# A change to a kernel

A Trainium2 kernel in Tile for eight cores. Each change is traced through the code before it is run; then its result is given, and at the end why.

## The inputs

From the reference program:

~~~python
D_MODEL = 1024
BATCH = 1
SEQ = 2048
DEPTH = 1
N_MEM = 256
GRID_W = 64
HEAD_DIM = 128
D_MIX = 2 * D_MODEL
A_WIDTH = D_MIX // 2
A_HEADS = A_WIDTH // HEAD_DIM
A_KV_HEADS = A_HEADS // 4
A_GROUP = A_HEADS // A_KV_HEADS
A_KV_WIDTH = A_KV_HEADS * HEAD_DIM
Q_BLOCK = 128
ROPE_AXIS_DIM = HEAD_DIM // 2
ROPE_THETA = 10000.0
B_WIDTH = D_MIX // 4
B_HEADS = B_WIDTH // HEAD_DIM
B_QKV_WIDTH = 3 * B_WIDTH
N_DIR = 2
CONV_K = 5
CHUNK = 64
M_WIDTH = D_MIX // 4
M_HEADS = M_WIDTH // HEAD_DIM
IN_WIDTHS = (A_WIDTH, A_KV_WIDTH, A_KV_WIDTH, B_QKV_WIDTH, N_DIR * B_HEADS, N_DIR * B_HEADS, M_WIDTH, D_MIX)
IN_WIDTH = A_WIDTH + 2 * A_KV_WIDTH + B_QKV_WIDTH + 2 * N_DIR * B_HEADS + M_WIDTH + D_MIX
EPS = 1e-6
kernel_name = "hybrid_parallel_axialgqa_gdeltanet_memxattn"
_drawn_inputs = setup_float32
def setup_float32(seed: int = 0) -> dict:
    key = jax.random.key(0)
    ks = jax.random.split(key, 16)
    f32 = jnp.float32
    nrm = lambda k, shp: jax.random.normal(k, shp, f32)
    dt = jnp.exp(jax.random.uniform(ks[8], (DEPTH, N_DIR, B_HEADS), f32, np.log(1e-3), np.log(1e-1)))
    return {
        "x": nrm(ks[0], (BATCH, SEQ, D_MODEL)),
        "mem": nrm(ks[1], (BATCH, N_MEM, D_MODEL)),
        "norm_pre_w": 1.0 + 0.02 * nrm(ks[2], (DEPTH, D_MODEL)),
        "w_in": nrm(ks[3], (DEPTH, D_MODEL, IN_WIDTH)) * D_MODEL ** -0.5,
        "q_norm_w": 1.0 + 0.02 * nrm(ks[4], (DEPTH, HEAD_DIM)),
        "k_norm_w": 1.0 + 0.02 * nrm(ks[5], (DEPTH, HEAD_DIM)),
        "conv_w": nrm(ks[6], (DEPTH, CONV_K, B_QKV_WIDTH)) * CONV_K ** -0.5,
        "a_log": jnp.log(jax.random.uniform(ks[7], (DEPTH, N_DIR, B_HEADS), f32, 1.0, 16.0)),
        "dt_bias": dt + jnp.log(-jnp.expm1(-dt)),
        "delta_norm_w": 1.0 + 0.02 * nrm(ks[9], (DEPTH, HEAD_DIM)),
        "mem_norm_w": 1.0 + 0.02 * nrm(ks[10], (DEPTH, D_MODEL)),
        "w_mem_kv": nrm(ks[11], (DEPTH, D_MODEL, 2 * M_WIDTH)) * D_MODEL ** -0.5,
        "w_out": nrm(ks[12], (DEPTH, D_MIX, D_MODEL)) * D_MIX ** -0.5,
        "norm_post_w": 1.0 + 0.02 * nrm(ks[13], (DEPTH, D_MODEL)),
    }
def setup_float32(seed=0):
    import zlib
    import numpy as np
    out = dict(_drawn_inputs(seed))
    spreads = {}
    factors = {'q_norm_w': 8.0,
     'k_norm_w': 8.0,
     'delta_norm_w': 3.708,
     'mem_norm_w': 8.0,
     'norm_post_w': 3.878}
    for name, (base, spread) in spreads.items():
        noise = np.random.default_rng([zlib.crc32(name.encode()), seed]).standard_normal(out[name].shape)
        drawn = base * np.exp(spread * noise) if base else spread * noise
        out[name] = __import__('jax').numpy.asarray(drawn.astype(out[name].dtype))
    for name, factor in factors.items():
        out[name] = (out[name] * factor).astype(out[name].dtype)
    return out
def setup_inputs():
    return {k: jnp.asarray(v).astype(jnp.bfloat16) for k, v in setup_float32(0).items()}
~~~

## The kernel

This version passes the check below.

~~~python
import math
import ml_dtypes
import numpy as np
import concourse.bass as bass
from concourse import mybir
BF = mybir.dt.bfloat16
F32 = mybir.dt.float32
U16 = mybir.dt.uint16
ACT = mybir.ActivationFunctionType
ALU = mybir.AluOpType
AX = mybir.AxisListType
PSUM = bass.MemoryType.PSUM
GROUP = [list(range(8))]
S = 2048
D = 1024
TOK = 256
NT = 16
EPS = 1e-6
ALL = ("core_a", "core_b", "hbm")
C_MNEG, C_ID, C_BD, C_M5, C_M5T, C_M6T, C_INC = (128 * i for i in range(7))
C_IST = 896
C_MST = 928
C_ROT = 1088
C_SEL = 1216
C_D = 1232
C_W = 1234
def input_shard_spec():
    return {
        "x": (None, ALL, None),
        "w_mem_kv": (None, None, ALL),
        "a_log": (None, "hbm", ("core_a", "core_b")),
        "dt_bias": (None, "hbm", ("core_a", "core_b")),
    }
def _dir_table():
    tab = np.zeros((2, 128, C_W), np.float32)
    r = np.arange(128)
    for d in range(2):
        t = tab[d]
        row, col = r[:, None], r[None, :]
        before = (row < col) if d == 0 else (row > col)
        upto = before | (row == col)
        t[:, C_MNEG : C_MNEG + 128] = np.where(upto, 0.0, -30000.0)
        t[:, C_ID : C_ID + 128] = np.eye(128)
        t[:, C_BD : C_BD + 128] = (row // 32) == (col // 32)
        after = (row > col) if d == 0 else (row < col)
        def lev(l):
            return after & ((row >> l) != (col >> l)) & ((row >> (l + 1)) == (col >> (l + 1)))
        t[:, C_M5 : C_M5 + 128] = lev(5)
        t[:, C_M5T : C_M5T + 128] = lev(5).T
        t[:, C_M6T : C_M6T + 128] = lev(6).T
        t[:, C_INC : C_INC + 128] = upto
        for p in range(128):
            t[p, C_IST + p % 32] = 1.0
        for l in range(5):
            m = lev(l)[:32, :32]
            t[:, C_MST + 32 * l : C_MST + 32 * (l + 1)] = np.tile(m, (4, 1))
        for i in range(128):
            q = (i % 64) // 32
            if q == 0:
                t[i + 32, C_ROT + i] = -1.0
            else:
                t[i - 32, C_ROT + i] = 1.0
        for p in range(64):
            t[p, C_SEL + p // 4] = 1.0
        t[:, C_D] = d
        t[:, C_D + 1] = 1 - d
    return tab.reshape(256, C_W).astype(ml_dtypes.bfloat16)
def _rope_table():
    inv = 10000.0 ** (-np.arange(0, 64, 2, dtype=np.float64) / 64)
    tok = np.arange(S)
    ang = np.zeros((128, S))
    for d in range(128):
        pos = tok // 64 if d < 64 else tok % 64
        ang[d] = pos * inv[d % 32]
    out = np.zeros((8, 128, 2, TOK), np.float32)
    for c in range(8):
        a = ang[:, c * TOK : (c + 1) * TOK]
        out[c, :, 0] = np.cos(a)
        out[c, :, 1] = np.sin(a)
    return out.reshape(1024, 2 * TOK)
def kernel(tc, ins, outs):
    nc = tc.nc
    out = outs[0]
    pe, ve, sc, gp, sy = nc.tensor, nc.vector, nc.scalar, nc.gpsimd, nc.sync
    lowp = nc.allow_low_precision(reason="bf16 operands, fp32 accumulation")
    lowp.__enter__()
    x, mem, w_in = ins["x"], ins["mem"], ins["w_in"]
    dirt = nc.inline_tensor(_dir_table(), name="dirtab")
    ropet = nc.inline_tensor(_rope_table(), name="ropetab")
    pid_s = sy.partition_id()
    dir_a = sc.partition_id() % 2
    import contextlib
    es = contextlib.ExitStack()
    P = es.enter_context(tc.tile_pool(name="main", bufs=1))
    W = es.enter_context(tc.tile_pool(name="wts", bufs=5))
    T2 = es.enter_context(tc.tile_pool(name="tmp2", bufs=2))
    T1 = es.enter_context(tc.tile_pool(name="tmp1", bufs=1))
    T3 = es.enter_context(tc.tile_pool(name="tmp3", bufs=3))
    PS = es.enter_context(tc.tile_pool(name="ps", bufs=2, space=PSUM))
    PT1 = es.enter_context(tc.tile_pool(name="pt1", bufs=1, space=PSUM))
    pd_open = tc.tile_pool(name="pd", bufs=2, space=PSUM)
    PD = pd_open.__enter__()
    def behind(inst, others):
        for o in others:
            tc.add_manual_dep(
                inst.ins, o.ins.name, mybir.DependencyInfo(mybir.DependencyClass.NoSync, mybir.DependencyReason.DATA), reason="activation table order"
            )
        return inst
    early_ln, silus, late_ln, sends, mids, soft = [], [], [], [], [], []
    def acc(name="s"):
        return PS.tile([128, 1024], F32, name=name, tag="s")
    def after(inst, other):
        tc.add_manual_dep(inst.ins, other.ins.name, mybir.DependencyInfo(mybir.DependencyClass.Sync, mybir.DependencyReason.DATA), reason="load behind exchange")
    def wload(col, tick=None):
        t = W.tile([128, 8, 512], BF, name="w", tag="w")
        ld = sy.dma_start(out=t[:], in_=w_in[0].rearrange("(k p) c -> p k c", p=128)[:, :, col : col + 512])
        if tick is not None:
            after(ld, tick)
        return t
    sc.preload_act_table_set("natural_log_exp_and_others")
    xt = P.tile([128, 2, D], BF, name="xt", tag="xt4")
    for t in range(2):
        sy.dma_start(out=xt[:, t, :], in_=x[0, t * 128 : (t + 1) * 128, :])
    cb = P.tile([128, C_W], BF, name="cb")
    sy.dma_start(out=cb[:], in_=dirt[bass.ds((pid_s % 2) * 128, 128), :])
    vec = P.tile([128, 64], BF, name="vec")
    V_PRE, V_MEM, V_Q, V_K, V_DN, V_AL, V_DT, V_CW = 0, 8, 16, 17, 18, 19, 20, 24
    sc.dma_start(out=vec[:, V_PRE : V_PRE + 8], in_=ins["norm_pre_w"][0].rearrange("(k p) -> p k", p=128))
    wab = P.tile([128, 8, 16], BF, name="wab")
    sc.dma_start(out=wab[:], in_=w_in[0].rearrange("(k p) c -> p k c", p=128)[:, :, 3072:3088])
    wq_b = wload(1536)
    sy.dma_start(out=vec[:, V_MEM : V_MEM + 8], in_=ins["mem_norm_w"][0].rearrange("(k p) -> p k", p=128))
    for nm, c in (("q_norm_w", V_Q), ("k_norm_w", V_K), ("delta_norm_w", V_DN)):
        sy.dma_start(out=vec[:, c : c + 1], in_=ins[nm][0].rearrange("(p o) -> p o", o=1))
    sy.dma_start(out=vec[:, V_AL : V_AL + 1], in_=ins["a_log"][0].to_broadcast([128, 1]))
    sy.dma_start(out=vec[:, V_DT : V_DT + 1], in_=ins["dt_bias"][0].to_broadcast([128, 1]))
    wk_b = wload(2048)
    wv_b = wload(2560)
    memt = P.tile([128, 2, D], BF, name="memt", tag="m4")
    sy.dma_start(out=memt[:], in_=mem[0].rearrange("(t p) d -> p t d", p=128))
    wm = P.tile([128, 8, 128], BF, name="wm", tag="w2")
    sy.dma_start(out=wm[:], in_=ins["w_mem_kv"][0].rearrange("(k p) c -> p k c", p=128))
    cwv = ins["conv_w"][0].rearrange("t (s c) -> s c t", s=3)
    for s in range(3):
        sy.dma_start(
            out=vec[:, V_CW + 5 * s : V_CW + 5 * (s + 1)],
            in_=cwv[s, bass.ds((pid_s // 2) * 128, 128), :],
        )
    rope = P.tile([128, 2, TOK], F32, name="rope", tag="r2")
    sy.dma_start(out=rope[:], in_=ropet[bass.ds(pid_s * 128, 128), :].rearrange("p (a b) -> p a b", a=2))
    w_kv = wload(1024)
    w_z = []
    vf = P.tile([128, 64], F32, name="vf")
    ident = cb[:, C_ID : C_ID + 128]
    ones_bf = P.tile([128, 128], BF, name="ones_bf")
    ve.memset(ones_bf[:], 1.0)
    ones_f = P.tile([128, 128], F32, name="ones_f")
    gp.memset(ones_f[:], 1.0)
    dflag = P.tile([128, 2], F32, name="dflag")
    incf = P.tile([128, 128], F32, name="incf")
    epst = P.tile([128, 1], F32, name="epst")
    gp.memset(epst[:], EPS)
    qkvp = P.tile([128, 3, S + 4], BF, name="qkvp", tag="q12")
    ve.memset(qkvp[:, :, 0:2], 0.0)
    ve.memset(qkvp[:, :, S + 2 : S + 4], 0.0)
    with tc.manual_schedule(engines={mybir.EngineType.PE}):
        warm = P.tile([128, 512], BF, name="warm", tag="h4")
        gp.memset(warm[:], 0.0)
        pwarm = acc("pwarm")
        for i in range(14):
            pe.matmul(pwarm[:, 0:512], lhsT=warm[:, 0:128], rhs=warm[:], start=True, stop=True)
        def norm_transpose(src, vcol, name):
            junk = T1.tile([128, D], BF, name="junk", tag="junk")
            ss = P.tile([128, 2], F32, name=name + "ss")
            for t in range(2):
                sc.activation(junk[:], src[:, t, :], ACT.Square, accum_out=ss[:, t : t + 1])
            rs = P.tile([128, 2], F32, name=name + "rs")
            sc.activation(rs[:], ss[:], ACT.Ln, scale=1.0 / D, bias=epst[:])
            early_ln.append(sc.activation(rs[:], rs[:], ACT.Exp, scale=-0.5))
            xs = P.tile([128, 2, D], BF, name=name + "xs", tag="xs4")
            for t in range(2):
                ve.tensor_scalar(out=xs[:, t, :], in0=src[:, t, :], scalar1=rs[:, t : t + 1], scalar2=None, op0=ALU.mult)
            ht = P.tile([128, 8, TOK], BF, name=name + "ht", tag="h4" if name == "x" else "mh4")
            for b in range(2):
                tr = PD.tile([128, 4, TOK], BF, name="trx", tag="d")
                for j in range(4):
                    for t in range(2):
                        k = b * 4 + j
                        pe.transpose(tr[:, j, t * 128 : (t + 1) * 128], xs[:, t, k * 128 : (k + 1) * 128], ident)
                for j in range(4):
                    k = b * 4 + j
                    if b == 0:
                        ve.tensor_scalar(out=ht[:, k, :], in0=tr[:, j, :], scalar1=vf[:, vcol + k : vcol + k + 1], scalar2=None, op0=ALU.mult)
                    else:
                        sc.activation(ht[:, k, :], tr[:, j, :], ACT.Copy, scale=vf[:, vcol + k : vcol + k + 1])
            return ht
        ve.tensor_copy(out=vf[:, 0:8], in_=vec[:, 0:8])
        hT = norm_transpose(xt, V_PRE, "x")
        def proj_T(ps, w, wc, start_col):
            for k in range(8):
                mm = pe.matmul(ps[:, start_col : start_col + TOK], lhsT=w[:, k, wc : wc + 128], rhs=hT[:, k, :], start=(k == 0), stop=(k == 7))
            return mm
        send1 = P.tile([128, 8, 768], BF, name="send1", tag="s12")
        sendab = P.tile([128, 8, 4], F32, name="sendab")
        pab = PD.tile([128, 32], F32, name="pab", tag="d")
        for t in range(2):
            for k in range(8):
                pe.matmul(pab[:, t * 16 : t * 16 + 16], lhsT=hT[:, k, t * 128 : (t + 1) * 128], rhs=wab[:, k, :], start=(k == 0), stop=(k == 7))
        for t in range(2):
            for ab in range(2):
                ve.tensor_copy(
                    out=sendab[:, :, t * 2 + ab].rearrange("p (h d) -> p h d", d=2),
                    in_=pab[:, t * 16 + ab * 8 : t * 16 + ab * 8 + 8].rearrange("p (d h) -> p h d", d=2),
                )
        abr = P.tile([128, 8, 4], F32, name="abr")
        with tc.collective(replica_groups=GROUP, shared_outs=[abr[:]], sems=1) as cc:
            (rsem,) = cc.sems
            i1 = cc.remote_dma_broadcast_einops(abr[:], sendab[:], remote_sem=rsem, rearrange="R p S f -> S p R f")
            cc.wait_inc(rsem, i1, acquire=[abr[:]])
        for s, wt in enumerate((wq_b, wk_b, wv_b)):
            ps = acc()
            for j in range(4):
                proj_T(ps, wt, j * 128, j * TOK)
            for hp in range(2):
                dst = send1[:, hp * 4 : hp * 4 + 4, s * TOK : (s + 1) * TOK].rearrange("p (h d) f -> p h d f", d=2)
                src = ps[:, hp * 512 : hp * 512 + 512].rearrange("p (h f) -> p h f", h=2).unsqueeze(2).to_broadcast([128, 2, 2, TOK])
                if hp == 0:
                    sc.copy(dst, src)
                else:
                    sends.append(ve.tensor_copy(out=dst, in_=src))
        ve.tensor_copy(out=vf[:, 16:21], in_=vec[:, 16:21])
        behind(ve.tensor_copy(out=vf[:, 24:39], in_=vec[:, 24:39]), sends)
        ve.tensor_copy(out=dflag[:], in_=cb[:, C_D : C_D + 2])
        ve.tensor_copy(out=incf[:], in_=cb[:, C_INC : C_INC + 128])
        with tc.collective(replica_groups=GROUP, shared_outs=[qkvp[:]], sems=1, stream=1) as cc:
            (rsem,) = cc.sems
            i2 = cc.remote_dma_broadcast_einops(
                qkvp[:, :, 2 : S + 2], send1[:].rearrange("p S (s f) -> p S s f", s=3), remote_sem=rsem, rearrange="R p S s f -> S p s (R f)"
            )
            cc.wait_inc(rsem, i2, acquire=[qkvp[:]])
        def rope_consts(vcol, scale, name):
            wv = vf[:, vcol : vcol + 1]
            cs = P.tile([128, TOK], BF, name=name + "c")
            ve.tensor_scalar(out=cs[:], in0=rope[:, 0, :], scalar1=wv, scalar2=scale, op0=ALU.mult, op1=ALU.mult)
            rt = P.tile([128, 128], BF, name=name + "r")
            ve.tensor_scalar(out=rt[:], in0=cb[:, C_ROT : C_ROT + 128], scalar1=wv, scalar2=None, op0=ALU.mult)
            sn = P.tile([128, TOK], BF, name=name + "s")
            ve.tensor_scalar(out=sn[:], in0=rope[:, 1, :], scalar1=scale, scalar2=None, op0=ALU.mult)
            return cs, sn, rt
        rk_c = rope_consts(V_K, 1.0, "rk")
        rq_c = rope_consts(V_Q, 128.0**-0.5, "rq")
        def rope_norm(ps, prt, pss, consts, dst, en):
            cs, sn, rt = consts
            raw = T2.tile([128, 512], BF, name="raw", tag="raw")
            (ve.tensor_copy if en is ve else sc.copy)(out=raw[:], in_=ps)
            sq = T2.tile([128, 512], BF, name="sq", tag="sq")
            sc.activation(sq[:], ps, ACT.Square)
            pe.matmul(prt, lhsT=rt[:], rhs=raw[:], start=True, stop=True)
            pe.matmul(pss, lhsT=ones_bf[:], rhs=sq[:], start=True, stop=True)
            rb = T2.tile([128, 512], F32, name="rsb", tag="rsb")
            behind(sc.activation(rb[:], pss, ACT.Ln, scale=1.0 / 128, bias=epst[:]), late_ln)
            ex = sc.activation(rb[:], rb[:], ACT.Exp, scale=-0.5)
            t1 = T2.tile([128, 512], F32, name="rt1", tag="rt1")
            v = lambda a: a.rearrange("p (h f) -> p h f", h=2)
            en.tensor_tensor(out=v(t1[:]), in0=v(raw[:]), in1=cs[:].unsqueeze(1).to_broadcast([128, 2, TOK]), op=ALU.mult)
            t2 = T1.tile([128, 512], F32, name="rt2", tag="junk")
            ve.tensor_tensor(out=v(t2[:]), in0=v(prt), in1=sn[:].unsqueeze(1).to_broadcast([128, 2, TOK]), op=ALU.mult)
            en.tensor_tensor(out=t1[:], in0=t1[:], in1=t2[:], op=ALU.add)
            en.tensor_tensor(out=dst, in0=t1[:], in1=rb[:], op=ALU.mult)
            return ex
        behind(ve.tensor_copy(out=vf[:, 8:16], in_=vec[:, 8:16]), sends[:2])
        mT = norm_transpose(memt, V_MEM, "m")
        send2 = T2.tile([128, 1280], BF, name="send2", tag="pp")
        pm = acc("pm")
        for t in range(2):
            for k in range(8):
                pe.matmul(pm[:, t * 128 : (t + 1) * 128], lhsT=mT[:, k, t * 128 : (t + 1) * 128], rhs=wm[:, k, :], start=(k == 0), stop=(k == 7))
        sc.copy(send2[:, 1024:1280], pm[:, 0:256])
        pk = acc("pk")
        for g in range(2):
            proj_T(pk, w_kv, g * 128, g * TOK)
        pv = acc("pv")
        for t in range(2):
            for k in range(8):
                pe.matmul(pv[:, t * 256 : (t + 1) * 256], lhsT=hT[:, k, t * 128 : (t + 1) * 128], rhs=w_kv[:, k, 256:512], start=(k == 0), stop=(k == 7))
        early_ln.append(rope_norm(pk[:, 0:512], pk[:, 512:1024], pv[:, 512:1024], rk_c, send2[:, 0:512], ve))
        sc.copy(send2[:, 512:1024], pv[:, 0:512])
        kv = P.tile([128, 8, 1280], BF, name="kv")
        with tc.collective(replica_groups=GROUP, shared_outs=[kv[:]], sems=1, stream=2) as cc:
            (rsem,) = cc.sems
            i1 = cc.remote_dma_broadcast_einops(kv[:], send2[:], remote_sem=rsem, repeat="R p f -> S p R f")
            cc.wait_inc(rsem, i1, acquire=[kv[:]])
        abf = abr[:].rearrange("p r (t a) -> p a (r t)", a=2)
        abo = P.tile([128, 2, 16], F32, name="abo")
        abt = P.tile([128, 2, 16], F32, name="abt")
        first = ve.tensor_scalar(out=abo[:], in0=abf, scalar1=dflag[:, 1:2], scalar2=None, op0=ALU.mult)
        behind(first, sends)
        first = ve.tensor_scalar(out=abt[:], in0=abf[:, :, ::-1], scalar1=dflag[:, 0:1], scalar2=None, op0=ALU.mult)
        behind(first, sends)
        ve.tensor_tensor(out=abo[:], in0=abo[:], in1=abt[:], op=ALU.add)
        spx = P.tile([128, 2, 16], F32, name="spx")
        ve.tensor_scalar(out=spx[:, 0, :], in0=abo[:, 0, :], scalar1=vf[:, V_DT : V_DT + 1], scalar2=None, op0=ALU.add)
        ve.tensor_scalar(out=spx[:, 1, :], in0=abo[:, 1, :], scalar1=-1.0, scalar2=None, op0=ALU.mult)
        spa = P.tile([128, 2, 16], F32, name="spa")
        sc.activation(spa[:], spx[:], ACT.Abs)
        sc.activation(spa[:], spa[:], ACT.Exp, scale=-1.0)
        early_ln.append(sc.activation(spa[:], spa[:], ACT.Ln, bias=1.0))
        ve.scalar_tensor_tensor(out=spa[:], in0=spx[:], scalar=0.0, in1=spa[:], op0=ALU.max, op1=ALU.add)
        eal = P.tile([128, 1], F32, name="eal")
        early_ln.append(sc.activation(eal[:], vf[:, V_AL : V_AL + 1], ACT.Exp))
        gt = P.tile([128, 16], F32, name="gt")
        ve.tensor_scalar(out=gt[:], in0=spa[:, 0, :], scalar1=eal[:], scalar2=-1.0, op0=ALU.mult, op1=ALU.mult)
        pg = PD.tile([128, 32], F32, name="pg", tag="d")
        pe.matmul(pg[:, 0:16], lhsT=incf[:], rhs=gt[:], start=True, stop=True)
        pe.matmul(pg[:, 16:32], lhsT=ones_f[:], rhs=gt[:], start=True, stop=True)
        gc = P.tile([128, 32], F32, name="gc")
        ve.tensor_copy(out=gc[:], in_=pg[:])
        dg = P.tile([128, 15, 128], BF, name="dg", tag="d4")
        gp.tensor_tensor(
            out=dg[:], in0=ident.unsqueeze(1).to_broadcast([128, 15, 128]), in1=vf[:, V_CW : V_CW + 15].unsqueeze(2).to_broadcast([128, 15, 128]), op=ALU.mult
        )
        qs = P.tile([128, 3, S], BF, name="qs", tag="s12")
        slot_off = [(dir_a * (15 - 2 * t) + t) * 128 for t in range(NT)]
        for t in range(NT):
            pc = PD.tile([128, 3, 128], F32, name="pc", tag="d")
            for s in range(3):
                for a in range(5):
                    lastc = pe.matmul(pc[:, s, :], lhsT=dg[:, s * 5 + a, :], rhs=qkvp[:, s, t * 128 + a : t * 128 + a + 128], start=(a == 0), stop=(a == 4))
            silus.append(behind(sc.activation(qs[:, :, bass.ds(slot_off[t], 128)], pc[:], ACT.Silu), early_ln))
        tick = silus[0]
        w_q = [wload(0, tick), wload(512, tick)]
        w_mq = wload(3088, tick)
        for i in range(4):
            w_z.append(wload(3600 + 512 * i, tick))
        w_o = []
        for i in range(4):
            t = W.tile([128, 4, D], BF, name="w", tag="w")
            sy.dma_start(out=t[:], in_=ins["w_out"][0, i * 512 : (i + 1) * 512, :].rearrange("(k p) c -> p k c", p=128))
            w_o.append(t)
        npw = P.tile([128, D], BF, name="npw")
        sy.dma_start(out=npw[:], in_=ins["norm_post_w"][0:1, :].to_broadcast([128, D]))
    late_ln.append(behind(sc.preload_act_table_set("natural_log_exp_and_others"), silus))
    lastg = lastc
    sqd = P.tile([128, 2, S], BF, name="sqd", tag="e8")
    pss = PD.tile([128, 32], F32, name="pss2", tag="d")
    behind(sc.activation(sqd[:, 1], qs[:, 1], ACT.Square), late_ln)
    ve.tensor_tensor(out=sqd[:, 0], in0=qs[:, 0], in1=qs[:, 0], op=ALU.mult)
    for s in (0, 1):
        for t in range(NT):
            c = s * 16 + t
            pe.matmul(pss[:, c : c + 1], lhsT=sqd[:, s, t * 128 : (t + 1) * 128], rhs=ones_bf[:, 0:1], start=True, stop=True)
    lnr = P.tile([128, 32], F32, name="lnr")
    behind(sc.activation(lnr[:], pss[:], ACT.Ln, bias=epst[:]), late_ln)
    ve.tensor_scalar(out=lnr[:], in0=lnr[:], scalar1=-0.5, scalar2=None, op0=ALU.mult)
    lnrq, lnrk = lnr[:, 0:16], lnr[:, 16:32]
    crr = P.tile([128, 3, 16], F32, name="crr")
    ve.tensor_tensor(out=crr[:, 0, :], in0=lnrk, in1=gc[:, 0:16], op=ALU.subtract)
    ve.scalar_tensor_tensor(out=crr[:, 1, :], in0=lnrq, scalar=-0.5 * math.log(128.0), in1=gc[:, 0:16], op0=ALU.add, op1=ALU.add)
    ve.tensor_tensor(out=crr[:, 2, :], in0=lnrk, in1=gc[:, 0:16], op=ALU.add)
    ve.tensor_tensor(out=crr[:, 2, :], in0=crr[:, 2, :], in1=spa[:, 1, :], op=ALU.subtract)
    scl = P.tile([128, 5, 16], F32, name="scl")
    ve.tensor_tensor(out=scl[:, 0, :], in0=crr[:, 0, :], in1=gc[:, 16:32], op=ALU.add)
    ve.tensor_copy(out=scl[:, 1:3, :], in_=crr[:, 1:3, :])
    ve.tensor_copy(out=scl[:, 3, :], in_=gc[:, 16:32])
    ve.tensor_scalar(out=scl[:, 4, :], in0=spa[:, 1, :], scalar1=-1.0, scalar2=None, op0=ALU.mult)
    sce = P.tile([128, 5, 16], F32, name="sce")
    mids.append(sc.activation(sce[:], scl[:], ACT.Exp))
    kt_s, r2_s, kb_s, dc_s, bv_s = (sce[:, i, :] for i in range(5))
    r2b = P.tile([128, 16], BF, name="r2b")
    ve.tensor_copy(out=r2b[:], in_=r2_s)
    rows = P.tile([128, 3, 16, 4], BF, name="rows")
    gp.memset(rows[:], 1.0)
    for i, o in ((0, 0), (1, 2), (2, 2)):
        ve.tensor_copy(out=rows[:, i, :, o], in_=crr[:, i, :])
        ve.tensor_tensor(out=rows[:, i, :, o + 1], in0=crr[:, i, :], in1=rows[:, i, :, o], op=ALU.subtract)
    prw = PD.tile([64, 3, 128], BF, name="prw", tag="d")
    for i in range(3):
        pe.transpose(prw[:, i, :], rows[:, i].rearrange("p t f -> p (t f)"), ident)
    r12 = P.tile([64, 256], BF, name="r12")
    ve.tensor_copy(out=r12[:], in_=prw[:, 1:3, :].rearrange("p a b -> p (a b)"))
    ltx = P.tile([64, 16, 128], BF, name="ltx", tag="d4")
    lt0 = P.tile([64, 128], BF, name="lt0")
    ve.tensor_copy(out=lt0[:], in_=prw[:, 0, :])
    for h in range(4):
        hs = slice(h * 4, h * 4 + 4)
        (ve, ve, ve, gp)[h].tensor_tensor(
            out=ltx[:, hs],
            in0=lt0[:].unsqueeze(1).to_broadcast([64, 4, 128]),
            in1=cb[0:64, C_SEL + h * 4 : C_SEL + h * 4 + 4].unsqueeze(2).to_broadcast([64, 4, 128]),
            op=ALU.mult,
        )
    mneg2 = cb[:, C_MNEG : C_MNEG + 128]
    E = P.tile([128, 16, 2, 128], BF, name="E", tag="e8")
    GE = P.tile([128, 16, 2, 128], BF, name="GE", tag="ge8")
    for tp in range(8):
        pe_t = PD.tile([128, 2, 2, 128], F32, name="pet", tag="d")
        for j in range(2):
            t = tp * 2 + j
            dst = pe_t[:, j].rearrange("p a b -> p (a b)")
            pe.matmul(dst, lhsT=ltx[:, t, :], rhs=r12[:], start=True, stop=False)
            pe.matmul(pe_t[:, j], lhsT=ident, rhs=mneg2.unsqueeze(1).to_broadcast([128, 2, 128]), start=False, stop=True)
        mids.append(sc.activation(E[:, tp * 2 : tp * 2 + 2], pe_t[:], ACT.Exp))
        pg_t = PD.tile([128, 2, 2, 128], F32, name="pgt", tag="d")
        for j in range(2):
            t = tp * 2 + j
            ts = slice(t * 128, (t + 1) * 128)
            pe.matmul(pg_t[:, j], lhsT=qs[:, 1, ts], rhs=qs[:, 0:2, ts], start=True, stop=True)
        ve.tensor_tensor(out=GE[:, tp * 2 : tp * 2 + 2], in0=pg_t[:], in1=E[:, tp * 2 : tp * 2 + 2], op=ALU.mult)
    qT = P.tile([128, 8, TOK], BF, name="qT")
    for hb in range(2):
        ps = acc("pq0")
        for j in range(4):
            proj_T(ps, w_q[hb], j * 128, j * TOK)
        ph = acc("pq1")
        for h in range(2):
            cs = slice(h * 512, h * 512 + 512)
            mids.append(rope_norm(ps[:, cs], ps[:, cs], ph[:, cs], rq_c, qT[:, hb * 4 + h * 2 : hb * 4 + h * 2 + 2, :].rearrange("p h f -> p (h f)"), gp))
    q12 = P.tile([128, 3, 16, 128], BF, name="q12", tag="q12")
    LTbd, qhT, uu = q12[:, 0], q12[:, 1], q12[:, 2]
    for h in range(2):
        ts = slice(h * 8, h * 8 + 8)
        ve.tensor_tensor(out=LTbd[:, ts], in0=GE[:, ts, 1, :], in1=cb[:, C_BD : C_BD + 128].unsqueeze(1).to_broadcast([128, 8, 128]), op=ALU.mult)
    mqT = P.tile([128, 4, TOK], BF, name="mqT", tag="w2")
    ps = acc("pmq")
    for j in range(4):
        proj_T(ps, w_mq, j * 128, j * TOK)
    sc.activation(mqT[:].rearrange("p h f -> p (h f)"), ps[:], ACT.Copy, scale=128.0**-0.5)
    mkT = P.tile([128, 4, 256], BF, name="mkT", tag="r2")
    ptr = PT1.tile([128, 4, 256], BF, name="ptm", tag="tr")
    for h in range(4):
        for mt in range(2):
            behind(pe.transpose(ptr[:, h, mt * 128 : (mt + 1) * 128], kv[:, h, 1024 + mt * 128 : 1024 + (mt + 1) * 128], ident), [lastg])
    ve.tensor_copy(out=mkT[:], in_=ptr[:])
    x3 = P.tile([128, 3, 16, 32], BF, name="x3", tag="xt4")
    Xst, XTs, Yn = x3[:, 0], x3[:, 1], x3[:, 2]
    Xbd = P.tile([128, 16, 128], BF, name="Xbd", tag="m4")
    XTb = P.tile([128, 16, 128], BF, name="XTb", tag="xs4")
    gp.tensor_copy(out=Xst, in_=cb[:, C_IST : C_IST + 32].unsqueeze(1).to_broadcast([128, 16, 32]))
    bd4 = cb[:, C_BD : C_BD + 128].rearrange("p (b c) -> p b c", b=4)
    def expand(dst, src, t0, n):
        for t in range(t0, t0 + n, n):
            ve.tensor_tensor(
                out=dst[:, t : t + n].rearrange("p t (b c) -> p t b c", b=4),
                in0=src[:, t : t + n].unsqueeze(2).to_broadcast([128, n, 4, 32]),
                in1=bd4.unsqueeze(1).to_broadcast([128, n, 4, 32]),
                op=ALU.mult,
            )
    for l in range(5):
        msk = cb[:, C_MST + 32 * l : C_MST + 32 * (l + 1)].bitcast(U16)
        for h in range(2):
            t0 = h * 8
            ts = slice(t0, t0 + 8)
            mb = msk.unsqueeze(1).to_broadcast([128, 8, 32])
            py = PD.tile([128, 8, 32], F32, name="py", tag="d")
            for t in range(t0, t0 + 8):
                pe.matmul(py[:, t - t0, :], lhsT=LTbd[:, t, :], rhs=Xst[:, t, :], start=True, stop=True)
            sc.activation(Yn[:, ts], py[:], ACT.Copy, scale=-1.0)
            if l == 0:
                ve.copy_predicated(Xst[:, ts], mb, Yn[:, ts])
            else:
                pz = PD.tile([128, 8, 32], F32, name="pz", tag="d")
                for t in range(t0, t0 + 8):
                    pe.matmul(pz[:, t - t0, :], lhsT=XTb[:, t, :], rhs=Yn[:, t, :], start=True, stop=True)
                ve.copy_predicated(Xst[:, ts], mb, pz[:])
            ve.transpose(XTs[:, ts].rearrange("p t c -> p (t c)"), Xst[:, ts].rearrange("p t c -> p (t c)"))
            expand(XTb, XTs, t0, 8)
            if l == 4:
                expand(Xbd, Xst, t0, 8)
    Y5 = P.tile([128, 16, 128], BF, name="Y5", tag="mh4")
    m5 = cb[:, C_M5 : C_M5 + 128].bitcast(U16).unsqueeze(1).to_broadcast([128, 4, 128])
    m5t = cb[:, C_M5T : C_M5T + 128].bitcast(U16).unsqueeze(1).to_broadcast([128, 4, 128])
    m6t = cb[:, C_M6T : C_M6T + 128].bitcast(U16).unsqueeze(1).to_broadcast([128, 4, 128])
    def grp():
        return PD.tile([128, 4, 128], F32, name="pgrp", tag="d")
    for lev in (5, 6):
        for q in range(4):
            ts = slice(q * 4, q * 4 + 4)
            py = grp()
            for j in range(4):
                pe.matmul(py[:, j, :], lhsT=GE[:, q * 4 + j, 1, :], rhs=Xbd[:, q * 4 + j, :], start=True, stop=True)
            sc.activation(Y5[:, ts], py[:], ACT.Copy, scale=-1.0)
            if lev == 5:
                pz = grp()
                for j in range(4):
                    pe.matmul(pz[:, j, :], lhsT=XTb[:, q * 4 + j, :], rhs=Y5[:, q * 4 + j, :], start=True, stop=True)
                ve.copy_predicated(Xbd[:, ts], m5, pz[:])
            pz = grp()
            for j in range(4):
                pe.matmul(pz[:, j, :], lhsT=Y5[:, q * 4 + j, :], rhs=XTb[:, q * 4 + j, :], start=True, stop=True)
            ve.copy_predicated(XTb[:, ts], m5t if lev == 5 else m6t, pz[:])
    kvb = P.tile([128, 2, 16, 128], BF, name="kvb", tag="e8")
    kbt, vbt = kvb[:, 0], kvb[:, 1]
    ktl = P.tile([128, 16, 128], BF, name="ktl", tag="d4")
    wT = P.tile([128, 16, 128], BF, name="wT", tag="m4")
    wtok = P.tile([128, 16, 128], BF, name="wtok", tag="mh4")
    MT = P.tile([128, 16, 128], BF, name="MT", tag="xt4")
    for q in range(4):
        ts = slice(q * 4, q * 4 + 4)
        ptr = PD.tile([128, 2, 4, 128], BF, name="ptr", tag="d")
        for j in range(4):
            t = q * 4 + j
            for s in range(2):
                pe.transpose(ptr[:, s, j, :], qs[:, 1 + s, t * 128 : (t + 1) * 128], ident)
        def bc(a):
            return a[:, ts].unsqueeze(2).to_broadcast([128, 4, 128])
        ve.tensor_tensor(out=kbt[:, ts], in0=ptr[:, 0], in1=bc(kb_s), op=ALU.mult)
        ve.tensor_tensor(out=ktl[:, ts], in0=ptr[:, 0], in1=bc(kt_s), op=ALU.mult)
        ve.tensor_tensor(out=vbt[:, ts], in0=ptr[:, 1], in1=bc(bv_s), op=ALU.mult)
        pq = grp()
        for j in range(4):
            t = q * 4 + j
            pe.matmul(pq[:, j, :], lhsT=r2b[:, t : t + 1].to_broadcast([128, 128]), rhs=ident, start=True, stop=True)
        ve.tensor_tensor(out=qhT[:, ts], in0=pq[:], in1=qs[:, 0, q * 512 : (q + 1) * 512].rearrange("p (a b) -> p a b", a=4), op=ALU.mult)
    for q in range(4):
        ts = slice(q * 4, q * 4 + 4)
        pu = grp()
        for j in range(4):
            t = q * 4 + j
            pe.matmul(pu[:, j, :], lhsT=XTb[:, t, :], rhs=vbt[:, t, :], start=True, stop=True)
        sc.copy(uu[:, ts], pu[:])
        pw = grp()
        for j in range(4):
            t = q * 4 + j
            pe.matmul(pw[:, j, :], lhsT=kbt[:, t, :], rhs=XTb[:, t, :], start=True, stop=True)
        sc.copy(wT[:, ts], pw[:])
        pw = grp()
        for j in range(4):
            t = q * 4 + j
            pe.matmul(pw[:, j, :], lhsT=XTb[:, t, :], rhs=kbt[:, t, :], start=True, stop=True)
        sc.copy(wtok[:, ts], pw[:])
        pw = grp()
        for j in range(4):
            t = q * 4 + j
            pe.matmul(pw[:, j, :], lhsT=wtok[:, t, :], rhs=ktl[:, t, :], start=True, stop=True)
        sc.activation(MT[:, ts], pw[:], ACT.Copy, scale=-1.0)
    send3 = P.tile([128, S], BF, name="send3", tag="e8")
    st_f = [P.tile([128, 128], F32, name=f"stf{i}") for i in range(2)]
    st = P.tile([128, 16, 128], BF, name="st", tag="mh4")
    gp.memset(st_f[0][:], 0.0)
    gp.memset(st[:, 0], 0.0)
    for t in range(NT):
        sf, sfn = st_f[t % 2], st_f[(t + 1) % 2]
        if t < NT - 1:
            p3 = PD.tile([128, 128], F32, name="p3", tag="d")
            pe.matmul(p3[:], lhsT=ktl[:, t, :], rhs=uu[:, t, :], start=True, stop=False)
            pe.matmul(p3[:], lhsT=MT[:, t, :], rhs=st[:, t], start=False, stop=True)
            dct = dc_s[:, t : t + 1]
            ve.scalar_tensor_tensor(out=st[:, t + 1], in0=sf[:], scalar=dct, in1=p3[:], op0=ALU.mult, op1=ALU.add)
            ve.scalar_tensor_tensor(out=sfn[:], in0=sf[:], scalar=dct, in1=p3[:], op0=ALU.mult, op1=ALU.add)
        if t % 4 == 3:
            ts = slice(t - 3, t + 1)
            p1 = grp()
            for j in range(4):
                pe.matmul(p1[:, j, :], lhsT=wT[:, t - 3 + j, :], rhs=st[:, t - 3 + j], start=True, stop=True)
            vn = T2.tile([128, 4, 128], BF, name="vn", tag="vn")
            ve.tensor_tensor(out=vn[:], in0=uu[:, ts], in1=p1[:], op=ALU.subtract)
            p2 = grp()
            for j in range(4):
                pe.matmul(p2[:, j, :], lhsT=st[:, t - 3 + j], rhs=qhT[:, t - 3 + j, :], start=True, stop=False)
                pe.matmul(p2[:, j, :], lhsT=vn[:, j], rhs=GE[:, t - 3 + j, 0, :], start=False, stop=True)
            for j in range(4):
                sc.copy(send3[:, bass.ds(slot_off[t - 3 + j], 128)], p2[:, j, :])
    rec3 = P.tile([128, 8, TOK], BF, name="rec3", tag="s12")
    with tc.collective(replica_groups=GROUP, shared_outs=[rec3[:]], sems=1) as cc:
        (rsem,) = cc.sems
        i1 = cc.remote_dma_broadcast_einops(rec3[:], send3[:].rearrange("p (S f) -> p S f", S=8), remote_sem=rsem, rearrange="R p S f -> S p R f")
        cc.wait_inc(rsem, i1, acquire=[rec3[:]])
    mixT = P.tile([128, 16, TOK], BF, name="mixT")
    pd_open.__exit__(None, None, None)
    PX = es.enter_context(tc.tile_pool(name="px", bufs=1, space=PSUM))
    def finish(po, rsum, blk0, qt):
        rinv = T2.tile([128, 4], F32, name="rinv", tag="rinv")
        ve.reciprocal(out=rinv[:], in_=rsum)
        rib = T2.tile([128, 4], BF, name="rib", tag="rib")
        ve.tensor_copy(out=rib[:], in_=rinv[:])
        pr = PT1.tile([128, 4, 128], F32, name="pr", tag="tr")
        for h in range(4):
            pe.matmul(pr[:, h, :], lhsT=rib[:, h : h + 1].to_broadcast([128, 128]), rhs=ident, start=True, stop=True)
        gt_ = T1.tile([128, 4, 128], F32, name="gtt", tag="junk")
        qsl = slice(qt * 128, (qt + 1) * 128)
        ve.tensor_tensor(out=gt_[:], in0=pr[:], in1=gz[:, blk0 : blk0 + 4, qsl], op=ALU.mult)
        ve.tensor_tensor(out=mixT[:, blk0 : blk0 + 4, qsl], in0=po[:], in1=gt_[:], op=ALU.mult)
    gz = P.tile([128, 16, TOK], BF, name="gz")
    def gate(b):
        ps = slot(f"z{b}")
        for j in range(4):
            proj_T(ps, w_z[b], j * 128, j * TOK)
        sc.copy(gz[:, 4 * b : 4 * b + 4, :].rearrange("p h f -> p (h f)"), ps[:])
        give(f"z{b}")
    def open_gates():
        for b in range(2):
            behind(sc.activation(gz[:, 8 * b : 8 * b + 8], gz[:, 8 * b : 8 * b + 8], ACT.Silu), mids)
        sc.preload_act_table_set("natural_log_exp_and_others")
    def recall_scores(qt):
        ps = slot(f"pm{qt}")
        for h in range(4):
            pe.matmul(ps[:, h * 256 : (h + 1) * 256], lhsT=mqT[:, h, qt * 128 : (qt + 1) * 128], rhs=mkT[:, h, :], start=True, stop=True)
        nm = T2.tile([128, 4], F32, name="nmm", tag="nmm")
        ve.tensor_reduce(out=nm[:], in_=ps[:].rearrange("p (h m) -> p h m", h=4), axis=AX.X, op=ALU.max, negate=True)
        return ps, nm
    def recall_weights(qt, ps, nm):
        rsum = T2.tile([128, 4], F32, name="rsm", tag="rsm")
        pmT = T1.tile([128, 2, 4, 128], BF, name="pmT", tag="pmT")
        pm_ = T2.tile([128, 4, 256], BF, name="pms", tag="pp")
        for h in range(4):
            sc.activation(pm_[:, h, :], ps[:, h * 256 : (h + 1) * 256], ACT.Exp, bias=nm[:, h : h + 1], accum_out=rsum[:, h : h + 1])
        give(f"pm{qt}")
        ptr = PT1.tile([128, 2, 4, 128], BF, name="ptm2", tag="tr")
        for h in range(4):
            for mt in range(2):
                pe.transpose(ptr[:, mt, h, :], pm_[:, h, mt * 128 : (mt + 1) * 128], ident)
        ve.tensor_copy(out=pmT[:], in_=ptr[:])
        return rsum, pmT
    def recall_values(qt, rsum, pmT):
        po = PT1.tile([128, 4, 128], F32, name="po", tag="po")
        for h in range(4):
            for mt in range(2):
                pe.matmul(po[:, h, :], lhsT=kv[:, 4 + h, 1024 + mt * 128 : 1024 + (mt + 1) * 128], rhs=pmT[:, mt, h, :], start=(mt == 0), stop=(mt == 1))
        finish(po, rsum[:], 12, qt)
    x2 = P.tile([128, 2, D], BF, name="x2", tag="xt4")
    sy.dma_start(out=x2[:], in_=x[0].rearrange("(t p) d -> p t d", p=128))
    ov = out[0].rearrange("(r q p) d -> q p r d", r=8, q=2)
    pys = [None, None]
    maxes = []
    LATE = 11
    def delta_out():
        obv = P.tile([128, 2, 4, TOK], F32, name="obv", tag="q12")
        ob, orv = obv[:, 0], obv[:, 1]
        r3 = rec3[:].rearrange("p (h d) f -> p h d f", d=2)
        behind(ve.tensor_tensor(out=ob, in0=r3[:, :, 0, :], in1=r3[:, :, 1, :], op=ALU.add), maxes)
        yield
        osq = T2.tile([128, 4, TOK], BF, name="osq", tag="fin")
        sc.activation(osq[:], ob, ACT.Square)
        for b in range(2):
            ps = PT1.tile([128, 512], F32, name="pob", tag="tr")
            pe.matmul(ps[:], lhsT=ones_bf[:], rhs=osq[:, 2 * b : 2 * b + 2].rearrange("p h f -> p (h f)"), start=True, stop=True)
            sc.activation(orv[:, 2 * b : 2 * b + 2].rearrange("p h f -> p (h f)"), ps[:], ACT.Ln, scale=1.0 / 128, bias=epst[:])
        yield
        sc.activation(orv, orv, ACT.Exp, scale=-0.5)
        yield
        ve.scalar_tensor_tensor(out=ob, in0=ob, scalar=vf[:, V_DN : V_DN + 1], in1=orv, op0=ALU.mult, op1=ALU.mult)
        ve.tensor_tensor(out=mixT[:, 8:12, :], in0=ob, in1=gz[:, 8:12, :], op=ALU.mult)
    def project(qt, blocks):
        if pys[qt] is None:
            py = slot(f"py{qt}")
            pys[qt] = [py[:, 0:512], py[:, 512:1024]]
        for b in blocks:
            for c in range(2):
                pe.matmul(
                    pys[qt][c],
                    lhsT=mixT[:, b, qt * 128 : (qt + 1) * 128],
                    rhs=w_o[b // 4][:, b % 4, c * 512 : (c + 1) * 512],
                    start=(b == 12),
                    stop=(b == (11 if qt == 0 else 7)),
                )
    def emit(qt):
        ss = T2.tile([128, 2], F32, name="oss", tag="oss")
        junk = T1.tile([128, 2, 512], BF, name="ojk", tag="junk")
        for c in range(2):
            sc.activation(junk[:, c], pys[qt][c], ACT.Square, accum_out=ss[:, c : c + 1])
        rs = T2.tile([128, 1], F32, name="ors", tag="ors")
        ve.tensor_tensor(out=rs[:], in0=ss[:, 0:1], in1=ss[:, 1:2], op=ALU.add)
        sc.activation(rs[:], rs[:], ACT.Ln, scale=1.0 / D, bias=epst[:])
        sc.activation(rs[:], rs[:], ACT.Exp, scale=-0.5)
        yo = T2.tile([128, D], F32, name="yo", tag="pp")
        fin = T2.tile([128, D], BF, name="fin", tag="fin")
        for c in range(2):
            cs = slice(c * 512, (c + 1) * 512)
            ve.scalar_tensor_tensor(out=yo[:, cs], in0=pys[qt][c], scalar=rs[:], in1=npw[:, cs], op0=ALU.mult, op1=ALU.mult)
            ve.tensor_tensor(out=fin[:, cs], in0=yo[:, cs], in1=x2[:, qt, cs], op=ALU.add)
            ev = P.tile([128, 8, 512], BF, name=f"ev{qt}{c}", tag="e8" if c == 0 else "ge8")
            with tc.collective(replica_groups=GROUP, shared_outs=[ev[:]], sems=1, stream=1 + c) as cc:
                (rsem,) = cc.sems
                i1 = cc.remote_dma_broadcast_einops(ev[:], fin[:, cs], remote_sem=rsem, repeat="R p f -> S p R f")
                cc.wait_inc(rsem, i1, acquire=[ev[:]])
            sy.dma_start(out=ov[qt, :, :, cs], in_=ev[:])
    free = ["s", "s"]
    held = {}
    def slot(name):
        kind = free.pop(0)
        t = acc(name) if kind == "s" else PX.tile([128, 1024], F32, name=name, tag="x")
        held[name] = kind
        return t
    def give(name):
        free.append(held.pop(name))
    units = [{} for _ in range(16)]
    ahead = [0]
    def scores(limit):
        while free and ahead[0] < limit:
            i = ahead[0]
            ahead[0] += 1
            u, c = i // 2, i % 2
            un = units[u]
            qt, g, h = u // 8, (u // 4) % 2, u % 4
            if c == 0:
                un["mx"] = T3.tile([128, 2], F32, name="mx", tag="mx")
                un["nm"] = T3.tile([128, 1], F32, name="nma", tag="nma")
                un["ps"] = []
            ps = slot(f"sc{i}")
            for k in range(2):
                r = 4 * c + 2 * k
                pe.matmul(
                    ps[:, k * 512 : (k + 1) * 512].rearrange("p (r f) -> p r f", r=2),
                    lhsT=qT[:, g * 4 + h, qt * 128 : (qt + 1) * 128],
                    rhs=kv[:, r : r + 2, g * 256 : (g + 1) * 256],
                    start=True,
                    stop=True,
                )
            maxes.append(ve.tensor_reduce(out=un["mx"][:, c : c + 1], in_=ps[:], axis=AX.X, op=ALU.max))
            un["ps"].append(ps)
            if c == 1:
                ve.tensor_reduce(out=un["nm"][:], in_=un["mx"][:], axis=AX.X, op=ALU.max, negate=True)
    def weigh(u, c):
        un = units[u]
        sc.activation(un["pp"][:, c * 1024 : (c + 1) * 1024], un["ps"][c][:], ACT.Exp, bias=un["nm"][:], accum_out=un["r2"][:, c : c + 1])
        give(f"sc{2 * u + c}")
    def flip(u, b):
        un = units[u]
        un["tr"] = PT1.tile([128, 8, 128], BF, name="tr", tag="tr")
        for j in range(8):
            kt = b * 8 + j
            pe.transpose(un["tr"][:, j, :], un["pp"][:, kt * 128 : (kt + 1) * 128], ident)
    def keep(u, b, eng):
        un = units[u]
        (sc.copy if eng is sc else ve.tensor_copy)(un["pT"][:, b * 8 : b * 8 + 8, u % 2, :], un["tr"][:])
    def values(u, half):
        un = units[u]
        g, h = (u // 4) % 2, u % 4
        if h == 1 and half == 0:
            un["po"] = PT1.tile([128, 4, 128], F32, name="po", tag="po")
        elif h == 3:
            un["po"] = units[u - 2]["po"]
        for kt in range(half * 8, half * 8 + 8):
            r, t = kt // 2, kt % 2
            pe.matmul(
                un["po"][:, h - 1 : h + 1, :],
                lhsT=kv[:, r, 512 + t * 256 + g * 128 : 512 + t * 256 + (g + 1) * 128],
                rhs=un["pT"][:, kt],
                start=(kt == 0),
                stop=(kt == 15),
            )
        if half == 1 and h == 3:
            finish(un["po"], un["rsum"][:], g * 4, u // 8)
    dout = delta_out()
    first = [12, 13, 14, 15, 0, 1, 2, 3, 8, 9, 10, 11]
    with tc.manual_schedule(engines={mybir.EngineType.PE, mybir.EngineType.Activation, mybir.EngineType.DVE}):
        scores(2)
        for u in range(16):
            un = units[u]
            un["rsum"] = T2.tile([128, 4], F32, name="rsa", tag="rsa") if u % 4 == 0 else units[u - 1]["rsum"]
            un["pT"] = T2.tile([128, 16, 2, 128], BF, name="pT", tag="pT") if u % 2 == 0 else units[u - 1]["pT"]
            un["r2"] = T3.tile([128, 2], F32, name="r2", tag="r2")
            un["pp"] = T2.tile([128, S], BF, name="pp", tag="pp")
            if u == LATE:
                free.append("x")
            lim = min(32, 2 * u + 5)
            if u == 4:
                open_gates()
            weigh(u, 0)
            if 0 <= u - LATE <= 3:
                project(0, [12, 13, 14, 15, 0, 1, 2, 3, 4, 5, 6, 7, 8, 9, 10, 11][4 * (u - LATE) : 4 * (u - LATE) + 4])
            if u == 15:
                emit(0)
                give("py0")
                project(1, first)
            scores(lim)
            flip(u, 0)
            weigh(u, 1)
            if u < 4:
                gate(u)
            if u in (5, 9):
                ps, nm = recall_scores(u // 8)
            else:
                scores(lim)
            keep(u, 0, sc)
            pair = u - 1 - u % 2
            if u in (5, 9):
                rm, pmT = recall_weights(u // 8, ps, nm)
                scores(lim)
            if pair > 0:
                values(pair, u % 2)
            if u in (5, 9):
                recall_values(u // 8, rm, pmT)
            flip(u, 1)
            keep(u, 1, sc if u < LATE or u % 4 == 1 else ve)
            ve.tensor_tensor(out=un["rsum"][:, u % 4 : u % 4 + 1], in0=un["r2"][:, 0:1], in1=un["r2"][:, 1:2], op=ALU.add)
            if u >= LATE - 2:
                next(dout, None)
        values(15, 0)
        values(15, 1)
        project(1, [4, 5, 6, 7])
        emit(1)
    es.close()
    lowp.__exit__(None, None, None)
~~~

## The check

Each version is built for the chip and then run in the instruction-level simulator with its race detector on. The run must end, and the outputs must be finite and agree with the reference within bounds. A version can fail by a data race, a semaphore race, a deadlock, NaN or inf, wrong values, a read of memory that it has not written, or a refusal by the build. The simulator fills memory that was never written with NaN and refuses most reads of bytes that still belong to an earlier tile. Tile gives a tile its slot at its first write; tiles of one tag take their slots in the order in which the code first writes them, while other ready work may be reordered; a deadlock over slots is found when the kernel is built. The race detector takes semaphore waits and drains, with what follows from them, as order. Queue order serves between TensorE's matmuls and transposes, except in the row-tile case below; on another engine it does not order a compute instruction's write after an earlier compute instruction's read, whatever the distance. It also counts as data races, when nothing orders them, two engines on one PSUM bank and 32-partition quadrant, reads included; two matmuls from different row tiles of one tiling mode into one bank and quadrant; and two Pool instructions in which different Q7 cores both read or both write the same 16 partitions, the cores being counted from each operand's start partition. A wait on an engine's compute instruction covers its earlier compute instructions. Most reads of SBUF or PSUM bytes last written under another tensor's name are refused, padding included.

## Change 1, to the kernel above

~~~diff
--- before.py
+++ after.py
@@ -723,6 +723,9 @@
     def keep(u, b, eng):
         un = units[u]
         (sc.copy if eng is sc else ve.tensor_copy)(un["pT"][:, b * 8 : b * 8 + 8, u % 2, :], un["tr"][:])
+    def settle(u):
+        if u >= 0:
+            keep(u, 1, sc if u < LATE or u % 4 == 1 else ve)
     def values(u, half):
         un = units[u]
         g, h = (u // 4) % 2, u % 4
@@ -757,6 +760,7 @@
             if u == 4:
                 open_gates()
             weigh(u, 0)
+            settle(u - 1)
             if 0 <= u - LATE <= 3:
                 project(0, [12, 13, 14, 15, 0, 1, 2, 3, 4, 5, 6, 7, 8, 9, 10, 11][4 * (u - LATE) : 4 * (u - LATE) + 4])
             if u == 15:
@@ -777,15 +781,15 @@
             if u in (5, 9):
                 rm, pmT = recall_weights(u // 8, ps, nm)
                 scores(lim)
+            flip(u, 1)
             if pair > 0:
                 values(pair, u % 2)
             if u in (5, 9):
                 recall_values(u // 8, rm, pmT)
-            flip(u, 1)
-            keep(u, 1, sc if u < LATE or u % 4 == 1 else ve)
             ve.tensor_tensor(out=un["rsum"][:, u % 4 : u % 4 + 1], in0=un["r2"][:, 0:1], in1=un["r2"][:, 1:2], op=ALU.add)
             if u >= LATE - 2:
                 next(dout, None)
+        settle(15)
         values(15, 0)
         values(15, 1)
         project(1, [4, 5, 6, 7])
~~~

### Trace

1. The diff by hunk.
 - Hunk 1 adds `settle(u)`. For `u >= 0` it calls `keep(u, 1, ...)`, which copies `un["tr"]` (PSUM pool `pt1`, tag "tr", bufs=1) into `un["pT"][:, 8:16, u % 2, :]`.
 - Hunk 2 calls `settle(u - 1)` right after `weigh(u, 0)`.
 - Hunk 3 moves `flip(u, 1)` ahead of `values`/`recall_values`, deletes the in-place `keep(u, 1, ...)`, and adds `settle(15)` after the loop.
 - No shape, semaphore or pool size changes.

2. Engine choice. The old call used `sc if u < LATE or u % 4 == 1 else ve`; `settle(u - 1)` evaluates the same expression on its own argument. For u=10 it gives `sc`, for u=11 `ve`, for u=13 `sc`, for u=15 `ve`. `settle(-1)` does nothing. All 16 second halves are copied once. This closes.

3. Is `un["tr"]` still the second flip's tile when `settle` reads it? `flip(u, 0)` and then `flip(u, 1)` set `units[u]["tr"]`; `flip(u+1, 0)` sets another unit's entry. `settle(u)` runs before `flip(u+1, 0)`, so the name is right.

4. Does `values` read `pT` before the late copy? `values(pair, u % 2)` uses pair = u-1-u%2: at u=2 pair is 1, at u=3 pair is 1. `settle(1)` is called at the start of trip 2, before `values(1, 0)`. At the end `settle(15)` precedes `values(15, 0)`. The data dependency is traced in the right order.

5. Tag "tr" has one slot, and its users are `tr`, `ptm2`, `pr` (in `finish`) and `pob` (in `delta_out`). Between `flip(u, 1)` and `settle(u)` the slot is now held across the end of trip u. The question is who first writes another "tr" tile in that window, and whether that writer's consumers stand ahead of `settle(u)` on the same engine. The block uses `manual_schedule` for PE, Activation and DVE, so the printed order is the order on each.

6. `finish` from `values` runs when half is 1 and h is 3: u=5 (pair 3), u=9 (pair 7), u=13 (pair 11). At u=5, PE order is `flip(5, 1)`, the value matmuls, then `pr`. `pr` needs the slot, so it waits for `keep(5, 1)`, on ScalarE behind `weigh(6, 0)`. That exponential needs scores 12 and 13 and the maximum. `weigh(5, 0)` freed a slot for score 12; the second free slot went to `recall_scores`, and `scores(lim)` after `recall_weights` issues score 13, before `values`. Their reductions precede `finish` on DVE.

7. Does `weigh(6, 0)` get its `pp` slot? Tag "pp" (bufs=2) goes pp(4), pp(5), `pms`, pp(6). pp(6) takes the slot of `pms`, read last by the transposes in `recall_weights`, which precede `pr` on PE. So `keep(5, 1)` can finish, then `pr`, then DVE's `gt_`. No ring at u=5; u=9 is alike, and u=13 needs no recall and also uses `sc`. `recall_values` at 5 and 9 takes its `pr` after the first one's DVE read. These close.

8. `delta_out`: `next(dout, None)` runs for `u >= LATE - 2`, that is from u=9. Trip 9 runs to the first yield: only the DVE add. Trip 10 runs the second segment: `sc.activation(osq[:], ob, ACT.Square)`, then for each b a `pob` tile with tag "tr", a PE matmul into it, and `sc.activation(orv..., ps[:], ACT.Ln, ...)`.

9. Orders at trip 10.
 - PE: `flip(10, 1)`, `values(9, 0)`, the `pob` matmul.
 - ScalarE: `keep(10, 0)`, Square, Ln on `pob` b=0, Ln b=1, then in trip 11 `weigh(11, 0)` and `settle(10)`, which is `sc.copy` since 10 < 11.
 The `pob` matmul is the first write of its tile, so it waits for release of the slot held by `tr` of `flip(10, 1)`, whose last reader is `settle(10)`. `settle(10)` stands behind Ln on ScalarE. The Trainium skill's PSUM page calls the ScalarE queue strict FIFO. Ln waits for the `pob` matmul.

10. Ring: `pob` matmul → `settle(10)` copy → Ln b=0 → `pob` matmul. The old code had `keep(10, 1)` before `next(dout, None)`, so the slot was free. With bufs=1 there is no second slot, and the manual schedule allows no reordering of Ln behind the copy.

11. Remaining places: later `dout` segments (u=11, 12) use no "tr" tile, and `emit(0)` at u=15 uses none. `settle(15)` on DVE follows trip 15's work without another "tr" writer between.

12. Weighing: step 10 is a closed cycle over one slot, independent of timing, and should be found while the kernel is scheduled at build. No race or value fault precedes it. The forecast is a deadlock.

Verdict before the run: it deadlocks (chance of passing: 3 in 100).

### Result

The version deadlocked.

~~~text
concourse.bass_interp.DeadlockException: Deadlock detected!
Tile pob_2574 (needed by I-2575, InstMatmult from kernel.py::636) is waiting for a slot of tag 'tr' of pool 'pt1' (bufs=1); all of that tag's slots are held by tr_2553.
If the tiles on a line above must be live at the same time, raise bufs= for their tag or give some of them another tag.
Core 0, ins I-2576, InstActivation from kernel.py::637 deadlocked waiting for instruction I-2575, InstMatmult from kernel.py::636 to complete in instruction I-2576
Core 0, ins I-2578, InstMatmult from kernel.py::636 deadlocked waiting for instruction I-2575, InstMatmult from kernel.py::636 to start in instruction I-2578
Core 0, ins I-2579, InstActivation from kernel.py::637 deadlocked waiting for instruction I-2578, InstMatmult from kernel.py::636 to complete in instruction I-2579
Core 0, ins I-2579, InstActivation from kernel.py::637 deadlocked waiting for instruction I-2576, InstActivation from kernel.py::637 to start in instruction I-2579
Core 0, ins I-2582, InstActivation from kernel.py::715 deadlocked waiting for instruction I-2579, InstActivation from kernel.py::637 to start in instruction I-2582
Core 0, ins I-2583, InstTensorCopy from kernel.py::725 deadlocked waiting for instruction I-2582, InstActivation from kernel.py::715 to start in instruction I-2583
Core 0, ins I-2585, InstMatmult from kernel.py::649 deadlocked waiting for instruction I-2578, InstMatmult from kernel.py::636 to start in instruction I-2585
Core 0, ins I-2586, InstMatmult from kernel.py::649 deadlocked waiting for instruction I-2585, InstMatmult from kernel.py::649 to start in instruction I-2586
Core 0, ins I-2587, InstMatmult from kernel.py::649 deadlocked waiting for instruction I-2585, 
~~~

## Trying a fix

Step 10 of the trace found this ring. `pob_2574` waits for the slot held by `tr_2553`; its Ln, I-2576, waits for matmul I-2575. On ScalarE, I-2582 (`weigh(11, 0)`) and I-2583 (`settle(10)`) stand behind. The `pob` segment has to be printed after the delayed copy.

~~~diff
--- before.py
+++ after.py
@@ -762,4 +762,6 @@
             weigh(u, 0)
             settle(u - 1)
+            if u >= LATE - 1:
+                next(dout, None)
             if 0 <= u - LATE <= 3:
                 project(0, [12, 13, 14, 15, 0, 1, 2, 3, 4, 5, 6, 7, 8, 9, 10, 11][4 * (u - LATE) : 4 * (u - LATE) + 4])
@@ -788,6 +790,4 @@
                 recall_values(u // 8, rm, pmT)
             ve.tensor_tensor(out=un["rsum"][:, u % 4 : u % 4 + 1], in0=un["r2"][:, 0:1], in1=un["r2"][:, 1:2], op=ALU.add)
-            if u >= LATE - 2:
-                next(dout, None)
         settle(15)
         values(15, 0)
~~~

The `pob` segment now follows `settle(10)` and precedes `flip(11, 0)`, so no unread `tr` tile holds the slot. The four segments run in trips 10 to 13, and the last writes `mixT` blocks 8 to 11 before `project` reads them in trip 14. Tiles and pool sizes are unchanged. The remaining risk is a second ring that the first hid, at `pr` in trip 13; recounting the score slots shows none. Chance of passing: 91 in 100.

The patched version passed the check.

The run confirms that printing the `delta_out` segments after the delayed copy closes the ring and that no second ring lay behind it; nothing was run on a chip. It cures the fault. All of change 1 stays; each `delta_out` segment is printed one trip later, behind that trip's `weigh(u, 0)` and `settle(u - 1)`. The hunks of change 1 were run only together.

## Why change 1 failed

The rule comes from the code and the message: with bufs=1, a first write needs a freed slot, and a manually ordered queue cannot bring the freeing copy forward. The original kernel had `keep(u, 1, ...)` before `next(dout, None)` in the same trip, which freed it.

The build stops while the instructions are being ordered, so no program exists and nothing reaches a chip.

The trace in hindsight. Steps 8 to 10 decided it, and they hold.

Step 5 is false in "its users are `tr`, `ptm2`, `pr` (in `finish`) and `pob`": `ptm`, transposed for `mkT`, has the tag too, so there are five.

Step 6 leaves out a call of `finish`: besides "u=5 (pair 3), u=9 (pair 7), u=13 (pair 11)", `values(15, 1)` after the loop is a fourth, with h=3 and half=1. It follows `settle(15)`, so the finding stands.

The failing run could not test what steps 6 and 7 cleared for u=13, since it stopped before. The patched version keeps those orders at u=5, 9 and 13 and passed, which bears them out.

To carry over. When the last read of a tile in a one-slot tag is moved into a later trip of a manually ordered loop, list every other tile of that tag first written in between. Check whether the moved read stands behind anything that waits for one of those first writes: a consumer ahead of it on the same engine, as here, or work that it needs from another engine and that is queued behind the write there.
